# A change to a kernel

A Trainium2 kernel in raw Bass. Each change is traced through the code before it is run; then its result is given, and at the end why.

## The inputs

From the reference program:

~~~python
D_MODEL = 1024
BATCH = 1
SEQ = 256
DEPTH = 1
CHUNK = 64
CONV_CH = D_MODEL // 2
CONV_WIDTH = 31
RET_HEADS = 8
RET_DV = (D_MODEL // 2) // RET_HEADS
RET_DK = RET_DV // 2
D_MIX = CONV_CH + RET_HEADS * RET_DV
N_MEM = 256
XATTN_HEADS = 4
XATTN_HEAD_DIM = D_MODEL // XATTN_HEADS
D_FF = 4 * D_MODEL
ROPE_BASE = 10000.0
EPS = 1e-6
IN_SPLITS = (CONV_CH, CONV_CH, RET_HEADS * RET_DK, RET_HEADS * RET_DK, RET_HEADS * RET_DV, RET_HEADS * RET_DV)
D_IN = sum(IN_SPLITS)
BRANCH_WIDTH = D_MODEL // 2
N_BRANCHES = 3
SB_HEADS = 8
SB_HEAD_DIM = BRANCH_WIDTH // SB_HEADS
SB_BLOCK = 128
SGU_LEN = 128
SGU_GROUPS = 4
SGU_GROUP_DIM = BRANCH_WIDTH // SGU_GROUPS
CONV_WIDTH_2 = 3
MEM_TOKENS = 256
XA_HEADS = 4
XA_HEAD_DIM = D_MODEL // XA_HEADS
FFN_HIDDEN = ((8 * D_MODEL // 3 + 255) // 256) * 256
W_QKV = 3 * BRANCH_WIDTH
W_SGU = 2 * BRANCH_WIDTH
W_CONV = 3 * BRANCH_WIDTH
W_GATES = N_BRANCHES * D_MODEL
IN_COLS = W_QKV + W_SGU + W_CONV + W_GATES
def setup_inputs(seed=0):
    out = dict(first_inputs(seed))
    for name, value in second_inputs(seed + 1).items():
        if name != "x":
            out[name + "_2"] = value
    return out
def setup_inputs(seed=0):
    import zlib
    import numpy as np
    out = dict(_drawn_inputs(seed))
    spreads = {}
    factors = {'conv_ln_w': 4.416,
     'conv_ln_b': 5.527,
     'ret_gn_w': 5.472,
     'norm_xattn_w': 8.0,
     'norm_mem_w': 8.0,
     'norm_mix_g_2': 2.737,
     'sgu_ln_g_2': 8.0,
     'sgu_ln_b_2': 8.0,
     'b_spatial_2': 8.0,
     'norm_xa_g_2': 8.0,
     'mem_norm_g_2': 8.0,
     'norm_ffn_g_2': 14.987,
     'final_g_2': 8.046,
     'norm_mlp_w': 3.385}
    for name, (base, spread) in spreads.items():
        noise = np.random.default_rng([zlib.crc32(name.encode()), seed]).standard_normal(out[name].shape)
        drawn = base * np.exp(spread * noise) if base else spread * noise
        out[name] = __import__('jax').numpy.asarray(drawn.astype(out[name].dtype))
    for name, factor in factors.items():
        out[name] = (out[name] * factor).astype(out[name].dtype)
    return out
~~~

## The kernel

This version passes the check below. Parts that the changes do not touch are left out, as marked.

~~~python
from contextlib import ExitStack
import numpy as np
import concourse.bass as bass
from concourse import mybir
F32 = mybir.dt.float32
F32R = mybir.dt.float32r
I32 = mybir.dt.int32
ACT = mybir.ActivationFunctionType
ALU = mybir.AluOpType
AX_X = mybir.AxisListType.X
P = 128
D = 1024
S = 256
TB = S // P
KD = D // P
HALF = D // 2
NMEM = 256
EPS = 1e-6
LN_EPS = 1e-5
SLAB = 2048
RING = 4
# ... lines 22 to 52 left out
I_SBQK = I_FF1 + 4 * G1
# ... lines 54 to 56 left out
I_FF2 = I_OUT2 + 12
N_SLABS = I_FF2 + 3 * G2
# ... lines 59 to 71 left out
    before = [i - RING if i >= RING else None for i in range(N_SLABS)]
    return place, uses, before
PLACE, USES, BEFORE = slab_places()
ROW_OF = {"conv_b": 0, "conv_ln_w": 4, "conv_ln_b": 8, "ret_gn_w": 12, "conv_w_2": 16}
# ... lines 76 to 79 left out
TAPS_FIRST = 9
# ... lines 81 to 86 stand in the diff
          "w_branch_2", "w_out_2", "w_q_xa_2", "w_k_xa_2", "w_v_xa_2", "w_o_xa_2",
          "w_gate_ffn_2", "w_up_ffn_2", "w_down_ffn_2", "final_g_2"]
def ff2_gate(g):
    return I_FF2 if g == 0 else I_FF2 + 3 * g - 1
# ... lines 91 to 100 left out
def build(nc, a, out):
    with ExitStack() as ctx:
# ... lines 103 to 107 left out
        def new(name, shape, dt=F32):
# ... lines 109 to 111 left out
        w_ring = new("w_ring", [P, RING, SLAB])
        w_lo = at("w_lo", [P, RING, SLAB], 0, F32R)
        w_hi = new("w_hi", [P, RING, SLAB], F32R)
        xh = new("xh", [P, KD, S], F32R)
        xl = new("xl", [P, KD, S], F32R)
# ... lines 117 to 129 left out
        xn = new("xn", [P, TB, D])
# ... lines 131 to 136 left out
        ones = new("ones", [P, P])
        later = new("later", [P, P])
        earlier = new("earlier", [P, P])
# ... lines 140 to 150 left out
        x_raw = at("x_raw", [P, KD, S], xn0)
# ... lines 152 to 175 left out
        c_sq = at("c_sq", [P, 4, S], t0)
# ... lines 177 to 184 left out
        hg_sq = at("hg_sq", [P, TB, D], t0)
        ff_h = at("ff_h", [P, 4, S], split0, F32R)
        ff_l = at("ff_l", [P, 4, S], split0 + D, F32R)
# ... lines 188 to 201 left out
        y_h = [at("ya_h", [P, 4, S], xn0, F32R), at("yb_h", [P, 4, S], split0, F32R),
               at("yc_h", [P, 4, S], split0 + 2 * D, F32R)]
        y_l = [at("ya_l", [P, 4, S], xn0 + D, F32R), at("yb_l", [P, 4, S], split0 + D, F32R),
               at("yc_l", [P, 4, S], split0 + 3 * D, F32R)]
        used = [0]
        def stats(n):
            used[0] += n
# ... lines 209 to 215 stand in the diff
        r_mean, r_var, r_y, r_t = stats(16), stats(16), stats(16), stats(16)
        bn6, bn2 = stats(6 * TB), stats(2 * TB)
        ps = ctx.enter_context(nc.psum_tensor("ps", [P, 8, 512], F32))
        def tok(b):
            return ps[:, b, :]
        def feat(b):
            return ps[:, 4 + b, :]
        def blocks(x):
            return x.rearrange("p (t n) -> p t n", n=S)
        def sem(name):
# ... lines 226 to 232 stand in the diff
        x_loaded = [sem("x_loaded0"), sem("x_loaded1")]
# ... lines 234 to 239 left out
        fill, const_ready, tables_ready, dist_set = sem("fill"), sem("const_ready"), sem("tables_ready"), sem("dist_set")
        ws_masked, pad3_ready = sem("ws_masked"), sem("pad3_ready")
        act_step, dve_step = sem("act_step"), sem("dve_step")
        norm_sq, norm_xn, norm_t, norm_hi, norm_lo = (sem(f"norm_{x}") for x in ("sq", "xn", "t", "hi", "lo"))
# ... lines 244 to 253 left out
        k_ready, v_ready = sem("k_ready"), sem("v_ready")
# ... lines 255 to 260 stand in the diff
        relu_ready, relu_sq, ff_hi, ff_lo = sem("relu_ready"), sem("relu_sq"), sem("ff_hi"), sem("ff_lo")
# ... lines 262 to 268 left out
        last_sq, y_ready, out_lead, out_tail, stored = (sem(x) for x in ("last_sq", "y_ready", "out_lead", "out_tail", "stored"))
        u_scaled = sem("u_scaled")
        gain_product, last_gain = sem("gain_product"), sem("last_gain")
        block = ctx.enter_context(nc.Block())
        UPD = {I_OUT1: 0, I_O1: 1, I_FF1: 2, I_OUT2: 3, I_O2: 4, I_FF2: 5}
        @block.sync
        def _(sp):
            def load(i, src, step=0, wait_step=0):
                s = PLACE[i]
                if BEFORE[i] is not None:
                    sp.wait_ge(slab_used, BEFORE[i] + 1 + wait_step)
                dst = w_ring[:, s, :].rearrange("p (k n) -> p k n", n=src.shape[2])
                sp.dma_start(dst, src).then_inc(w_loaded[s], 16)
            def panel_a(w, col, n=256):
                return w.rearrange("(k p) n -> p k n", p=P)[:, :, col:col + n]
            def rows_b_form(w, row, col=0, n=D, nk=2):
                return w[row:row + nk * P, col:col + n].rearrange("(k p) n -> p k n", p=P)
            w_in = a["w_in"]
# ... lines 287 to 298 stand in the diff
            load(I_CONV + 3, panel_a(w_in, HALF + 256))
            sp.dma_start(mem_tok[:, :, :], a["mem"].rearrange("a (t p) d -> p (a t) d", p=P)).then_inc(mem_loaded, 16)
            sp.dma_start(ws_t[:, :, :], a["w_spatial_t"].rearrange("g s t -> s g t")).then_inc(ws_loaded, 16)
            for j in range(2):
                load(I_QK + j, rows_b_form(w_in, 512 * j, 2 * HALF, HALF, 4))
# ... lines 304 to 371 left out
            load(i + 1, wu[:, :, 256 * (G2 - 1):256 * G2])
# ... lines 373 to 382 stand in the diff
            def load_gain(n):
                if n > 0:
                    pool.wait_ge(gain_used, n)
# ... lines 386 to 391 stand in the diff
            pool.wait_ge(fill, 3)
            pool.affine_select(out=ident[:, :], in_=ident[:, :], compare_op=ALU.not_equal, fill=1.0, base=0,
                               pattern=[[-1, P]], channel_multiplier=1).then_inc(const_ready, 1)
            pool.iota(dist_i[:, :], pattern=[[1, S]], base=0, channel_multiplier=-1).then_inc(tables_ready, 1)
# ... lines 396 to 409 stand in the diff
            pool.wait_ge(rv_ready, 2)
# ... lines 411 to 419 left out
        def _(pe):
            def mm3(o, left, right, first, last):
                (lh, ll), (rh, rl) = left, right
                pe.matmul(o, lh, rh, start=first, stop=False)
                pe.matmul(o, lh, rl, start=False, stop=False)
                return pe.matmul(o, ll, rh, start=False, stop=last)
            def slab(i, n):
                s = PLACE[i]
                return tuple(w[:, s, :].rearrange("p (k n) -> p k n", n=n) for w in (w_hi, w_lo))
            def form_a(i, banks, xt, n=256, step=0, ready=None, low_ready=None):
                if i > 1:
                    pe.wait_ge(lo_done, weight_count(i) + step)
                wh, wl = slab(i, n)
                nk = SLAB // n
# ... lines 434 to 442 stand in the diff
                        o = feat(banks[b // 2])[:, (b % 2) * S:(b % 2 + 1) * S]
                        if low_ready and b == 0:
                            pe.matmul(o, wh[:, k, c], xt[0][:, k, :], start=k == 0, stop=False)
                            pe.matmul(o, wl[:, k, c], xt[0][:, k, :], start=False, stop=False)
                            low_ready(k)
                            mm = pe.matmul(o, wh[:, k, c], xt[1][:, k, :], start=False, stop=k == nk - 1)
                        else:
                            mm = mm3(o, (wh[:, k, c], wl[:, k, c]), (xt[0][:, k, :], xt[1][:, k, :]), k == 0, k == nk - 1)
                mm.then_inc(slab_used, 1)
            def form_b_rows(i, k0, xt, tbs, first, last, step=0, n=D, kks=None):
                pe.wait_ge(lo_done, weight_count(i) + step)
                wh, wl = slab(i, n)
                nk = SLAB // n
                for kk in kks or range(nk):
                    for tb in tbs:
                        t = slice(tb * P, (tb + 1) * P)
                        for half in range(n // HALF):
                            c = slice(half * HALF, (half + 1) * HALF)
# ... lines 461 to 472 stand in the diff
                for j in range(2):
                    ready(order[j])
                    if second and j == 0:
                        form_b_rows(i0, 2 * order[0], xt, (0,), True, False)
                        second()
                        form_b_rows(i0, 2 * order[0], xt, (1,), True, False).then_inc(slab_used, 1)
                    else:
                        form_b_rows(i0 + j, 2 * order[j], xt, (0, 1), j == 0, False).then_inc(slab_used, 1)
                for j in (2, 3):
                    ready(order[j])
                    mm = form_b_rows(i0 + j, 2 * order[j], xt, (0,), False, j == 3)
                mm.then_inc(tb0_done, 1)
                form_b_rows(i0 + 2, 2 * order[2], xt, (1,), False, False, kks=(0,))
                between()
                form_b_rows(i0 + 2, 2 * order[2], xt, (1,), False, False, kks=(1,)).then_inc(slab_used, 1)
                form_b_last(i0 + 3, 2 * order[3], xt, (0, 1), 0, True).then_inc(half_done, 1)
                form_b_last(i0 + 3, 2 * order[3], xt, (0, 1), 1, True).then_inc(slab_used, 1)
            def form_b_half(i0, bank, xt, between=None):
                for j in range(2):
                    pe.wait_ge(lo_done, weight_count(i0 + j))
                    wh, wl = slab(i0 + j, HALF)
# ... lines 494 to 502 left out
            def memory_transpose(n, src, ms):
                pe.wait_ge(norm_xn, 2 * n + 2)
                for m in ms:
# ... lines 506 to 511 left out
                    mm.then_inc(slab_used if n == N_MEM2 and m == 3 else norm_t, 1)
            def normed(n):
                pe.wait_ge(norm_lo, KD * (n + 1))
            def raw_transpose(n, tb, upd=None):
                first = {bank: k1 for bank, k0, k1 in raw_pieces(n, 0)}
                for m, (bank, k0, k1) in enumerate(raw_pieces(n, tb)):
                    if upd is not None:
                        pe.wait_ge(h_updated, 6 * upd + 2 * tb + m + 1)
                    if tb == 1 and bank in first:
                        pe.wait_ge(raw_lo, 16 * (n - R_XA) + first[bank])
                    for k in range(k0, k1):
                        mm = pe.transpose(ps[:, bank, (k - k0) * P:(k - k0 + 1) * P], h[:, tb, k * P:(k + 1) * P], ident[:, :])
                    mm.then_inc(raw_t, 1)
# ... lines 525 to 531 stand in the diff
                mm.then_inc(row_t, 1)
            k_done, v_done = ((k1_lo, 1), (k2_lo, 4)), ((v1_lo, 4), (v2_lo, 4))
            def x_attention(b, i_q, i_o, ready, between):
                def scores(hd):
                    pe.wait_ge(xq_ready, 4 * b + hd + 1)
                    pe.wait_ge(*k_done[b])
                    for tb in range(TB):
                        u = TB * hd + tb
                        if u >= 4:
                            pe.wait_ge(xexp_ready, 8 * b + u - 3)
# ... lines 542 to 546 left out
                def turn(hd):
                    for tb in range(TB):
                        u = TB * hd + tb
                        pe.wait_ge(xp_ready, 8 * b + u + 1)
                        for m in range(2):
                            mm = pe.transpose(feat(hd)[:, m * S + tb * P:m * S + (tb + 1) * P],
                                              prob[:, u % 4, m * P:(m + 1) * P], ident[:, :])
                    mm.then_inc(xp_t, 1)
# ... lines 555 to 568 left out
                turn(0)
                form_a(i_q + 3, (3,), (xh, xl))
                scores(2)
                values(0)
# ... lines 573 to 579 stand in the diff
                        turn(3)
                        values(2)
# ... lines 582 to 590 stand in the diff
            form_a(3, (3,), x_t)
            pe.wait_ge(row_ready, 1)
            form_b_half(I_QK, 0, x_t)
# ... lines 594 to 664 left out
            ret_transpose()
# ... lines 666 to 672 stand in the diff
            for tb in range(TB):
                for c in range(4):
                    mm = pe.matmul(feat(3 - 2 * tb)[:, 0:P], ones[:, :], c_acc[:, c, tb * P:(tb + 1) * P], start=c == 0, stop=c == 3)
# ... lines 676 to 678 left out
            form_b_rows(I_OUT1, 2 * OUT1_ORDER[0], x_t, (0,), True, False)
# ... lines 680 to 686 stand in the diff
            spread(ROW_CONV, feat(2))
            form_b_rows(I_OUT1 + 1, 2 * OUT1_ORDER[1], x_t, (0, 1), False, False).then_inc(slab_used, 1)
            pe.wait_ge(conv_lo, 1)
            for j in (2, 3):
                mm = form_b_rows(I_OUT1 + j, 2 * OUT1_ORDER[j], x_t, (0,), False, j == 3)
            mm.then_inc(tb0_done, 1)
# ... lines 693 to 695 left out
            form_b_rows(I_OUT1 + 2, 2 * OUT1_ORDER[2], x_t, (1,), False, False, kks=(1,)).then_inc(slab_used, 1)
            form_b_last(I_OUT1 + 3, 2 * OUT1_ORDER[3], x_t, (0, 1), 0, True).then_inc(half_done, 1)
            form_b_last(I_OUT1 + 3, 2 * OUT1_ORDER[3], x_t, (0, 1), 1, True).then_inc(slab_used, 1)
# ... lines 699 to 836 left out
            def glu_out(i, done, first=False, step=0):
                pe.wait_ge(glu_lo, done)
                form_b_rows(i, 0, (ff_h, ff_l), (0, 1), first, False, step=step).then_inc(slab_used, 1)
# ... lines 840 to 851 left out
            form_b_rows(N_SLABS - 2, 0, (ff_h, ff_l), (0,), False, False)
            pe.wait_ge(glu_lo, G2)
            form_b_rows(N_SLABS - 1, 2, (ff_h, ff_l), (0,), False, True).then_inc(tb0_done, 1)
# ... lines 855 to 861 stand in the diff
            def after(ins):
                count[0] += 1
                ins.then_inc(act_step, 1)
                act.wait_ge(act_step, count[0])
            def hi(i, turn=0):
                s = PLACE[i]
                act.wait_ge(w_loaded[s], 16 * (USES[i] + 1 + (s == 0)) + 16 * turn)
                act.activation(w_hi[:, s, :], w_ring[:, s, :], ACT.Copy).then_inc(hi_done, 1)
            def norm_square(src, tb, use, junk=None):
                if use + tb > 0:
                    act.wait_ge(norm_sq, 2 * use + tb)
                act.activation(xn[:, tb, :] if junk is None else junk, src[:, tb, :], ACT.Square,
                               accum_out=sq_sum[:, 2 * use + tb:2 * use + tb + 1]).then_inc(norm_sq, 1)
# ... lines 875 to 884 left out
            def raw_split_hi(n, tb, which=range(4)):
                for m, (bank, k0, k1) in enumerate(raw_pieces(n, tb)):
# ... lines 887 to 889 left out
                    for k in range(k0, k1):
                        act.activation(xh[:, k, tb * P:(tb + 1) * P], ps[:, bank, (k - k0) * P:(k - k0 + 1) * P], ACT.Copy,
                                       scale=cols_g[:, KD * n + k:KD * n + k + 1]).then_inc(raw_hi, 1)
            def row_copy(m, bank):
                act.wait_ge(row_t, m + 1)
                act.activation(r_row[:, 0, :], bank[:, 0:S], ACT.Copy).then_inc(row_ready, 1)
            def used_slab(i):
                act.wait_ge(slab_used, i + 1)
            def boundary(n, use, nxt):
# ... lines 899 to 902 left out
                hi(nxt + 2)
# ... lines 904 to 920 stand in the diff
                norm_square(h, tb, Q_MIX, c_acc[:, :, :].rearrange("p c t -> p (c t)"))
            hi(3)
            hi(4)
            row_copy(ROW_MIX, tok(0))
# ... lines 925 to 931 left out
            act.wait_ge(mix_lo, KD)
# ... lines 933 to 1016 left out
            for tb in range(TB):
                t = slice(tb * P, (tb + 1) * P)
                act.wait_ge(conv_normed, tb + 1)
                for c in range(4):
                    ins = act.activation(c_out[:, c, t], c_acc[:, c, t], ACT.Silu, bias=cols_a[:, ROW_OF["conv_ln_b"] + c:ROW_OF["conv_ln_b"] + c + 1],
                                         scale=cols_a[:, ROW_OF["conv_ln_w"] + c:ROW_OF["conv_ln_w"] + c + 1])
# ... lines 1023 to 1026 left out
            def x_attention(b, i_q, i_o):
# ... lines 1028 to 1030 left out
                def exps(hd):
                    for u in range(TB * hd, TB * hd + TB):
                        act.wait_ge(xmax_ready, 8 * b + u + 1)
                        act.activation(prob[:, u % 4, :], tok(u % 4)[:, 0:NMEM], ACT.Exp, bias=xneg[:, u:u + 1], scale=r_xa[:, u % TB:u % TB + 1],
                                       accum_out=xsum[:, u:u + 1]).then_inc(xexp_ready, 1)
                def p_t(hd):
# ... lines 1037 to 1039 left out
                    act.activation(probT_h[:, hd % 2, :, :], blocks(feat(hd)), ACT.Copy).then_inc(xp_hi, 1)
                def out_hi(hd):
                    act.wait_ge(xo_ready, 4 * b + hd + 1)
                    act.activation(xh[:, 2 * hd:2 * hd + 2, :], blocks(feat(hd)), ACT.Copy).then_inc(xo_hi, 1)
                q(0)
                q(1)
                hi(i_o)
                exps(0)
                hi(i_o + 1)
                q(2)
                p_t(0)
# ... lines 1051 to 1059 stand in the diff
                p_t(3)
                out_hi(2)
                hi(i_o + 3)
                out_hi(3)
            x_attention(0, I_Q1, I_O1)
            boundary(R_MLP, Q_MLP, I_FF1)
            def mlp1(g, first=False, splits=True):
                step = 0 if first else 4 * g
                two = 0 if first else 2 * g
                for c in range(2):
                    act.wait_ge(slab_used, I_FF1 + c + 1 + step)
# ... lines 1071 to 1074 left out
                    act.activation(ff_h[:, 2 * c:2 * c + 2, :], blocks(ff_r[:, c, :]), ACT.Square).then_inc(ff_hi, 1)
# ... lines 1076 to 1151 left out
            act.activation(y_h[1][:, :, :], ug[:, :, :], ACT.Copy).then_inc(yb_hi, 1)
            act.wait_ge(yc_ready, 2)
            act.activation(y_h[2][:, :, :], acc3[:, :, :], ACT.Copy).then_inc(yc_hi, 1)
            def merged_split(half):
                act.wait_ge(merge_done, 5 + half)
                act.activation(xh[:, 4 * half:4 * half + 4, :], merged[:, 4 * half:4 * half + 4, :], ACT.Copy).then_inc(merged_hi, 1)
            for n in range(BRANCHES):
                for half in range(2):
# ... lines 1160 to 1165 left out
                        sb_logs(2)
# ... lines 1167 to 1179 stand in the diff
                        hi(i + 5)
# ... lines 1181 to 1188 left out
            def glu(g, i, first=False, last=False, step=0, turn=0):
# ... lines 1190 to 1196 left out
                elif not first:
                    hi(nxt, turn)
                    hi(nxt + 1, turn)
                    act.wait_ge(slab_used, i + 3 + step)
                act.wait_ge(glu_ready, g + 1)
                act.activation(ff_h[:, 2:4, :] if last else ff_h[:, 0:2, :], blocks(ff_u[:, 0, :]), ACT.Copy).then_inc(glu_hi, 1)
                if not last:
                    hi(nxt + 2, turn)
            glu(0, I_FF2, first=True)
            glu(1, ff2_gate(1))
            with act.Fori(0, 2) as t:
                for c in range(2, 6):
# ... lines 1209 to 1221 stand in the diff
            def after(ins):
                count[0] += 1
                ins.then_inc(dve_step, 1)
                dve.wait_ge(dve_step, count[0])
            def lo(i, step=0):
                s = PLACE[i]
                dve.wait_ge(hi_done, weight_count(i) + step)
                dve.tensor_tensor(w_lo[:, s, :], w_ring[:, s, :], w_hi[:, s, :].bitcast(F32), ALU.subtract).then_inc(lo_done, 1)
# ... lines 1230 to 1259 left out
            def update(upd, last_slab, scale=None):
                def add(tb, part, parts):
                    if tb == 0:
                        dve.wait_ge(tb0_done, upd + 1)
                    elif 2 * part < parts:
                        dve.wait_ge(half_done, upd + 1)
                    else:
                        dve.wait_ge(slab_used, last_slab + 1)
                    n = D // parts
                    c = slice(part * n, (part + 1) * n)
                    new = tok(2 * tb + part * n // HALF)[:, part * n % HALF:part * n % HALF + n]
                    if scale is None:
                        ins = dve.tensor_tensor(h[:, tb, c], new, h[:, tb, c], ALU.add)
                    else:
                        ins = dve.scalar_tensor_tensor(h[:, tb, c], new, scale[:, tb:tb + 1], h[:, tb, c], ALU.mult, ALU.add)
                    ins.then_inc(h_updated, 1)
                def block(tb):
                    parts = 2 + 2 * tb
                    for part in range(parts):
                        add(tb, part, parts)
                return add, block
            def boundary(n, upd, last_slab, use, r, nxt):
                _, update_block = update(upd, last_slab)
# ... lines 1283 to 1290 left out
                if n == R_XA:
                    dve.wait_ge(k1_hi, 1)
                    dve.tensor_tensor(k_split[0][1][:, :, :], kT[:, :, :], k_split[0][0][:, :, :].bitcast(F32), ALU.subtract).then_inc(k1_lo, 1)
# ... lines 1294 to 1311 stand in the diff
            scales_on_diagonal(r_mix)
            lo(3)
            lo(4)
            def scaled_gate(j):
                dve.wait_ge(slab_used, 2 * j + 2)
# ... lines 1317 to 1469 left out
            dve.tensor_tensor(xl[:, 4:8, :], retT[:, :, :], xh[:, 4:8, :].bitcast(F32), ALU.subtract).then_inc(ret_lo, 1)
# ... lines 1471 to 1476 left out
            for tb in range(TB):
                t = slice(tb * P, (tb + 1) * P)
                dve.wait_ge(conv_mean, tb + 1)
                dve.scalar_tensor_tensor(c_acc[:, :, t], feat(3 - 2 * tb)[:, 0:P].unsqueeze(1).broadcast_to([P, 4, P]), -1.0 / HALF,
# ... lines 1481 to 1487 stand in the diff
            for tb in range(TB):
                t = slice(tb * P, (tb + 1) * P)
                dve.tensor_tensor(c_acc[:, :, t], c_acc[:, :, t], feat(2)[:, t].unsqueeze(1).broadcast_to([P, 4, P]), ALU.mult).then_inc(conv_normed, 1)
            lo(29)
            for tb in range(TB):
                t = slice(tb * P, (tb + 1) * P)
                dve.wait_ge(conv_hi, tb + 1)
                dve.tensor_tensor(xl[:, 0:4, t], c_out[:, :, t], xh[:, 0:4, t].bitcast(F32), ALU.subtract).then_inc(conv_lo, 1)
# ... lines 1496 to 1498 left out
            def x_attention(b, i_o):
# ... lines 1500 to 1509 left out
                def out_lo(hd):
                    dve.wait_ge(xo_hi, 4 * b + hd + 1)
                    f = slice(2 * hd, 2 * hd + 2)
                    dve.tensor_tensor(xl[:, f, :], blocks(feat(hd)), xh[:, f, :].bitcast(F32), ALU.subtract).then_inc(xo_lo, 1)
                def q_lo(j):
                    dve.wait_ge(xq_hi, 4 * b + j + 1)
                    f = slice(2 * j, 2 * j + 2)
                    dve.tensor_tensor(q_l[:, f, :], blocks(feat(j)), q_h[:, f, :].bitcast(F32), ALU.subtract).then_inc(xq_ready, 1)
                def p_lo(hd):
                    dve.wait_ge(xp_hi, 4 * b + hd + 1)
                    dve.tensor_tensor(probT_l[:, hd % 2, :, :], blocks(feat(hd)), probT_h[:, hd % 2, :, :].bitcast(F32), ALU.subtract).then_inc(xpT_ready, 1)
# ... lines 1521 to 1527 left out
                lo(i_o + 1)
                q_lo(2)
                p_lo(0)
                maxima(1)
                normalise(1)
# ... lines 1533 to 1541 stand in the diff
                lo(i_o + 2)
                p_lo(3)
                out_lo(2)
                lo(i_o + 3)
                out_lo(3)
# ... lines 1547 to 1569 left out
            _, update_block = update(UPD[I_FF1], I_SBQK - 1, r_mlp)
# ... lines 1571 to 1600 left out
            for tb in range(TB):
                dve.tensor_scalar(h[:, tb, :], xn[:, tb, :], r_f[:, tb:tb + 1], None, ALU.mult).then_inc(h_scaled, 1)
# ... lines 1603 to 1605 left out
            for j in range(2):
                dve.wait_ge(slab_used, I_ZU + j + 1)
# ... lines 1608 to 1612 left out
                m = earlier[:, :].unsqueeze(1).unsqueeze(1).broadcast_to([P, 2, 2, P])
                return dve.tensor_tensor(v, v, m, ALU.mult)
# ... lines 1615 to 1621 stand in the diff
                after(sb_mask(sb_m))
                dve.sem_inc(sb_pen, 1)
                dve.scalar_tensor_tensor(sb_e[:, :, :], z, 0.0, sb_l[:, :, :], ALU.min, ALU.subtract).then_inc(sb_z_read, 1)
            def sb_argument(p):
                dve.wait_ge(sb_cum, p + 1)
                dve.wait_ge(sb_z_read, p + 1)
                dve.tensor_tensor(sb_e[:, :, :], sb_e[:, :, :], ps[:, 2:4, 0:SB_COLS], ALU.subtract).then_inc(sb_arg, 1)
# ... lines 1629 to 1631 left out
            def sb_split(p):
                dve.wait_ge(sb_hi, p + 1)
                dve.tensor_tensor(y_l[0][:, p, :], tok(2)[:, 0:S], y_h[0][:, p, :].bitcast(F32), ALU.subtract).then_inc(sb_lo, 1)
# ... lines 1635 to 1712 left out
            def merged_split(half):
                dve.wait_ge(merged_hi, half + 1)
                f = slice(4 * half, 4 * half + 4)
                dve.tensor_tensor(xl[:, f, :], merged[:, f, :], xh[:, f, :].bitcast(F32), ALU.subtract).then_inc(merged_lo, 1)
            for n in range(BRANCHES):
                for half in range(2):
                    i = I_BR + 6 * n + 3 * half
                    r = 2 * n + half
                    for j in range(2):
                        dve.wait_ge(slab_used, i + j + 1)
# ... lines 1723 to 1727 left out
                    if r == 0:
                        sb_masked(1)
                        lo(i + 3)
# ... lines 1731 to 1738 stand in the diff
                    m = merged[:, 4 * half:4 * half + 4, :]
# ... lines 1740 to 1761 left out
            def glu(g, i, first=False, last=False, step=0):
# ... lines 1763 to 1772 left out
                dve.wait_ge(slab_used, i + 2 + step)
# ... lines 1774 to 1780 left out
                dve.tensor_tensor(ff_l[:, f, :], blocks(ff_u[:, 0, :]), ff_h[:, f, :].bitcast(F32), ALU.subtract).then_inc(glu_lo, 1)
                if not last:
                    lo(nxt + 2, step)
            glu(0, I_FF2, first=True)
            glu(1, ff2_gate(1))
            with dve.Fori(0, 2) as t:
# ... lines 1787 to 1818 stand in the diff
    nc = bacc.Bacc("TRN2", target_bir_lowering=False, num_devices=1)
# ... lines 1820 to 1834 left out
~~~

## The check

Each version is built for the chip and then run in the instruction-level simulator with its race detector on. The run must end, and the outputs must be finite and agree with the reference within bounds. A version can fail by a data race, a semaphore race, a deadlock, NaN or inf, wrong values, a read of memory that it has not written, or a refusal by the build. The simulator fills memory that was never written with NaN and refuses most reads of bytes that still belong to an earlier tile.

## Change 1, to the kernel above

~~~diff
--- before.py
+++ after.py
@@ -81,6 +81,8 @@
 OUT1_ORDER = (2, 3, 0, 1)
 C3_COLS = [(5 + w) * HALF + 256 * j for j in range(2) for w in (1, 2)] + [5 * HALF, 5 * HALF + 256]
 SB_START = I_ZV + 1
+LAST_PARTS = [[slice(0, HALF), slice(HALF, D)], [slice(0, HALF), slice(HALF, HALF + S), slice(HALF + S, D)]]
+LEAD = 640
 ARENA, ARENA_WORDS = 16512, 53184
 INPUTS = ["x", "mem", "positions", "w_in", "w_out", "xq_w", "xkv_w", "xo_w", "mlp_up_w", "mlp_down_w", "norm_f_w",
           "mem_2", "w_in_2", "sgu_ln_g_2", "sgu_ln_b_2", "b_spatial_2",
@@ -209,7 +211,8 @@
             assert used[0] <= 256
             return stat[:, used[0] - n:used[0]]
         sq_sum = stats(2 * 9)
-        sq_last = stats(4)
+        sq_last = stats(5)
+        warm = stats(1)
         nv, ny, nt = stats(2), stats(2), stats(2)
         r_mix, r_mem, r_mem2, r_xa, r_mlp, r_f, r_mix2, r_ff2 = (stats(2) for _ in range(8))
         xmax, xneg, xsum, xinv = stats(8), stats(8), stats(8), stats(8)
@@ -226,7 +229,8 @@
             return ctx.enter_context(nc.semaphore(name))
         w_loaded = [sem(f"w_loaded{s}") for s in range(RING)]
         hi_done, lo_done, slab_used = sem("hi_done"), sem("lo_done"), sem("slab_used")
-        chunk_loaded = [sem(f"chunk_loaded{m}") for m in range(3)]
+        chunk_loaded = [sem(f"chunk_loaded{m}") for m in range(4)]
+        ones_set = sem("ones_set")
         part_hi, part_lo = sem("part_hi"), sem("part_lo")
         second_loaded = sem("second_loaded")
         mix_hi, mix_lo, cols_loaded, ws_loaded = (sem(x) for x in ("mix_hi", "mix_lo", "cols_loaded", "ws_loaded"))
@@ -255,6 +259,7 @@
         k1_hi, k1_lo, v1_lo, k2_lo, v2_lo = (sem(x) for x in ("k1_hi", "k1_lo", "v1_lo", "k2_lo", "v2_lo"))
         xq_hi, xp_hi = sem("xq_hi"), sem("xp_hi")
         tb0_done, half_done, h_updated = sem("tb0_done"), sem("half_done"), sem("h_updated")
+        quarter_done = sem("quarter_done")
         xq_ready, xs_ready, xmax_ready, xexp_ready = sem("xq_ready"), sem("xs_ready"), sem("xmax_ready"), sem("xexp_ready")
         xp_ready, xp_t, xpT_ready = sem("xp_ready"), sem("xp_t"), sem("xpT_ready")
         xo_ready, xo_hi, xo_lo = sem("xo_ready"), sem("xo_hi"), sem("xo_lo")
@@ -287,12 +292,16 @@
             ring0, ring1 = (w_ring[:, s, :].rearrange("p (k n) -> p k n", n=256) for s in range(2))
             x_t = a["x_t"].rearrange("(k p) t -> p k t", p=P)
             sp.dma_start(cols[:, :], a["cols"]).then_inc(cols_loaded, 16)
+            lead, rest = slice(0, P), slice(P, 2 * P)
             for m in range(4):
-                k, loaded = slice(2 * m, 2 * m + 2), w_loaded[0] if m == 3 else chunk_loaded[m]
-                sp.dma_start(x_raw[:, k, :], x_t[:, k, :]).then_inc(loaded, 16)
-                sp.dma_start(ring0[:, k, :], panel_a(w_in, 0)[:, k, :]).then_inc(loaded, 16)
-            sp.dma_start(ring1[:, 0:4, :], panel_a(w_in, HALF)[:, 0:4, :]).then_inc(second_loaded, 16)
-            sp.dma_start(ring1[:, 4:8, :], panel_a(w_in, HALF)[:, 4:8, :]).then_inc(w_loaded[1], 16)
+                k = slice(2 * m, 2 * m + 2)
+                sp.dma_start(x_raw[:, k, :], x_t[:, k, :]).then_inc(chunk_loaded[m], 16)
+                sp.dma_start(ring0[:, k, lead], panel_a(w_in, 0, P)[:, k, :]).then_inc(chunk_loaded[m], 16)
+            for m in range(2):
+                k = slice(4 * m, 4 * m + 4)
+                sp.dma_start(ring0[:, k, rest], panel_a(w_in, P, P)[:, k, :]).then_inc(w_loaded[0], 16)
+            sp.dma_start(ring1[:, :, lead], panel_a(w_in, HALF, P)).then_inc(second_loaded, 16)
+            sp.dma_start(ring1[:, :, rest], panel_a(w_in, HALF + P, P)).then_inc(w_loaded[1], 16)
             load(I_CONV + 2, panel_a(w_in, 256))
             for tb in range(TB):
                 sp.dma_start(h[:, tb, :], a["x"][0, tb * P:(tb + 1) * P, :]).then_inc(x_loaded[tb], 16)
@@ -373,10 +382,8 @@
             load(i + 2, wd[:, 2 * G2 - 4:2 * G2 - 2, :])
             load(N_SLABS - 1, wd[:, 2 * G2 - 2:2 * G2, :])
             for tb in range(TB):
-                for half in range(2):
-                    c = slice(half * HALF, (half + 1) * HALF)
-                    sp.wait_ge((out_lead, out_tail)[half], tb + 1)
-                    sp.dma_start(out[0, tb * P:(tb + 1) * P, c], xn[:, tb, c]).then_inc(stored, 16)
+                sp.wait_ge(out_lead, tb + 1)
+                sp.dma_start(out[0, tb * P:(tb + 1) * P, 0:LEAD], xn[:, tb, 0:LEAD]).then_inc(stored, 16)
             sp.wait_ge(stored, 16 * 2 * TB)
         @block.gpsimd
         def _(pool):
@@ -386,6 +393,7 @@
                 w = a[GAIN_ROWS[n]]
                 w = w if len(w.shape) == 1 else w.squeeze(0)
                 pool.dma_start(gain[:, :], w.partition_broadcast(P)).then_inc(gain_loaded, 16)
+            pool.memset(ones[:, :], 1.0).then_inc(ones_set, 1)
             pool.memset(ident[:, :], 0.0).then_inc(fill, 1)
             pool.memset(later[:, :], 1.0).then_inc(fill, 1)
             pool.memset(earlier[:, :], 1.0).then_inc(fill, 1)
@@ -396,14 +404,13 @@
             for f in range(ROPE_HALF):
                 pool.memset(freq[:, f:f + 1], float(INV_FREQ[f])).then_inc(tables_ready, 1)
             pool.memset(u_pad[:, :, 0:CONV_W - 1], 0.0).then_inc(tables_ready, 1)
-            pool.memset(ones[:, :], 1.0).then_inc(const_ready, 1)
             pool.wait_ge(x_loaded[1], 16)
             pool.dma_start(pos_i[:, :], a["positions"].rearrange("a (t p) -> p (a t)", p=P), allow_slow_non_contiguous=True).then_inc(pos_loaded, 16)
             pool.affine_select(out=later[:, :], in_=later[:, :], compare_op=ALU.is_gt, fill=0.0, base=0,
                                pattern=[[-1, P]], channel_multiplier=1).then_inc(const_ready, 1)
             pool.affine_select(out=earlier[:, :], in_=earlier[:, :], compare_op=ALU.is_gt, fill=0.0, base=0,
                                pattern=[[1, P]], channel_multiplier=-1).then_inc(const_ready, 1)
-            pool.wait_ge(const_ready, 4)
+            pool.wait_ge(const_ready, 3)
             pool.wait_ge(ws_loaded, 16)
             pool.memset(ws_t[CHUNK:P, :, 0:CHUNK], 0.0).then_inc(ws_masked, 1)
             pool.wait_ge(ws_masked, 1)
@@ -434,9 +441,11 @@
                 for b in range(n // P):
                     for k in range(nk):
                         if i == 0 and b == 0 and k % 2 == 0:
-                            pe.wait_ge(*((lo_done, 1) if k == 6 else (part_lo, k // 2 + 1)))
-                        if i == 1 and b == 0 and k % 4 == 0:
-                            pe.wait_ge(*((lo_done, 2) if k else (part_lo, 4)))
+                            pe.wait_ge(part_lo, k // 2 + 1)
+                        if i == 0 and b == 1 and k % 4 == 0:
+                            pe.wait_ge(*((lo_done, 1) if k else (part_lo, 5)))
+                        if i == 1 and k == 0:
+                            pe.wait_ge(*((lo_done, 2) if b else (part_lo, 6)))
                         if ready and b == 0:
                             ready(k)
                         c = slice(b * P, (b + 1) * P)
@@ -461,12 +470,12 @@
                             mm = mm3(tok(2 * tb + half) if n == D else None, (xt[0][:, k0 + kk, t], xt[1][:, k0 + kk, t]),
                                      (wh[:, kk, c], wl[:, kk, c]), first and kk == 0, last and kk == nk - 1)
                 return mm
-            def form_b_last(i, k0, xt, kks, half, last, step=0):
+            def form_b_last(i, k0, xt, kks, half, last, step=0, cut=slice(0, HALF)):
                 pe.wait_ge(lo_done, weight_count(i) + step)
                 wh, wl = slab(i, D)
-                c = slice(half * HALF, (half + 1) * HALF)
+                c = slice(half * HALF + cut.start, half * HALF + cut.stop)
                 for kk in kks:
-                    mm = mm3(tok(2 + half), (xt[0][:, k0 + kk, P:S], xt[1][:, k0 + kk, P:S]), (wh[:, kk, c], wl[:, kk, c]),
+                    mm = mm3(tok(2 + half)[:, cut], (xt[0][:, k0 + kk, P:S], xt[1][:, k0 + kk, P:S]), (wh[:, kk, c], wl[:, kk, c]),
                              False, last and kk == kks[-1])
                 return mm
             def form_b(i0, xt, order, ready, between, second=None):
@@ -525,7 +534,8 @@
             def raw_ready(n):
                 return [lambda k, done=done: pe.wait_ge(done, 16 * (n - R_XA) + 9 + k) for done in (raw_hi, raw_lo)]
             def spread(m, bank):
-                pe.wait_ge(const_ready, 2)
+                pe.wait_ge(ones_set, 1)
+                pe.wait_ge(const_ready, 1)
                 for tb in range(TB):
                     pe.wait_ge(diag_ready, 2 * m + tb + 1)
                     mm = pe.matmul(bank[:, tb * P:(tb + 1) * P], ones[:, :], diag[:, tb, :], start=True, stop=True)
@@ -573,7 +583,6 @@
                 turn(1)
                 scores(3)
                 values(1)
-                turn(2)
                 pe.wait_ge(xexp_ready, 8 * b + 6)
                 def head(s):
                     if s == 1:
@@ -582,9 +591,12 @@
                     if s == 2:
                         values(3)
                     pe.wait_ge(xo_lo, 4 * b + s + 1)
-                form_b(i_o, (xh, xl), range(4), head, between, lambda: pe.wait_ge(xexp_ready, 8 * (b + 1)))
+                def second():
+                    turn(2)
+                    pe.wait_ge(xexp_ready, 8 * (b + 1))
+                form_b(i_o, (xh, xl), range(4), head, between, second)
             x_t, m_t = (xh, xl), (mem_h, mem_l)
-            form_a(0, (0,), x_t, ready=lambda k: pe.wait_ge(mix_lo, k + 1))
+            form_a(0, (0,), x_t, ready=lambda k: pe.wait_ge(mix_hi, k + 1), low_ready=lambda k: pe.wait_ge(mix_lo, k + 1))
             form_a(1, (1,), x_t)
             form_a(2, (2,), x_t)
             spread(ROW_MIX, tok(0))
@@ -666,7 +678,7 @@
             pe.wait_ge(s_dec_ready, RET_HEADS)
             for j in range(4):
                 form_b_rows(I_V2 + j, 2 * j, m2_t, (0, 1), j == 0, j == 3).then_inc(slab_used, 1)
-            pe.wait_ge(const_ready, 4)
+            pe.wait_ge(const_ready, 3)
             pe.wait_ge(conv_step, 4 * CONV_W)
             pe.wait_ge(ret_ready, 1)
             pe.wait_ge(k2_lo, 4)
@@ -680,7 +692,7 @@
             pe.wait_ge(conv_squared, 2)
             for tb in range(TB):
                 for c in range(4):
-                    mm = pe.matmul(feat(0)[:, tb * P:(tb + 1) * P], c_sq[:, c, tb * P:(tb + 1) * P], ones[:, :], start=c == 0, stop=c == 3)
+                    mm = pe.matmul(feat(0)[:, tb:tb + 1], c_sq[:, c, tb * P:(tb + 1) * P], ones[:, 0:1], start=c == 0, stop=c == 3)
             mm.then_inc(conv_var, 1)
             pe.wait_ge(v2_lo, 4)
             form_b_rows(I_OUT1, 2 * OUT1_ORDER[0], x_t, (1,), True, False).then_inc(slab_used, 1)
@@ -855,7 +867,8 @@
             form_b_last(N_SLABS - 2, 0, (ff_h, ff_l), (0, 1), 0, False)
             form_b_last(N_SLABS - 1, 2, (ff_h, ff_l), (0, 1), 0, True).then_inc(half_done, 1)
             form_b_last(N_SLABS - 2, 0, (ff_h, ff_l), (0, 1), 1, False).then_inc(slab_used, 1)
-            form_b_last(N_SLABS - 1, 2, (ff_h, ff_l), (0, 1), 1, True).then_inc(slab_used, 1)
+            form_b_last(N_SLABS - 1, 2, (ff_h, ff_l), (0, 1), 1, False, cut=slice(0, S)).then_inc(quarter_done, 1)
+            form_b_last(N_SLABS - 1, 2, (ff_h, ff_l), (0, 1), 1, True, cut=slice(S, HALF)).then_inc(slab_used, 1)
         @block.scalar
         def _(act):
             count = [0]
@@ -904,17 +917,25 @@
                 for tb in range(TB):
                     norm_square(h, tb, use)
                 hi(nxt + 3)
+            act.wait_ge(ones_set, 1)
+            act.activation(warm, ones[:, 0:1], ACT.Copy)
             act.wait_ge(cols_loaded, 16)
+            ring, high = ([w[:, s, :].rearrange("p (k n) -> p k n", n=256) for s in range(2)] for w in (w_ring, w_hi))
+            lead, rest = slice(0, P), slice(P, 2 * P)
             for m in range(4):
-                act.wait_ge(w_loaded[0] if m == 3 else chunk_loaded[m], 32)
+                act.wait_ge(chunk_loaded[m], 32)
+                q = slice(2 * m, 2 * m + 2)
+                act.activation(high[0][:, q, lead], ring[0][:, q, lead], ACT.Copy).then_inc(part_hi, 1)
                 for k in (2 * m, 2 * m + 1):
                     act.activation(xh[:, k, :], x_raw[:, k, :], ACT.Copy, scale=cols_g[:, KD * R_MIX + k:KD * R_MIX + k + 1]).then_inc(mix_hi, 1)
-                q = slice(SLAB // 4 * m, SLAB // 4 * (m + 1))
-                act.activation(w_hi[:, 0, q], w_ring[:, 0, q], ACT.Copy).then_inc(hi_done if m == 3 else part_hi, 1)
+            act.wait_ge(w_loaded[0], 32)
             for m in range(2):
-                q = slice(SLAB // 2 * m, SLAB // 2 * (m + 1))
-                act.wait_ge(*((w_loaded[1], 16) if m else (second_loaded, 16)))
-                act.activation(w_hi[:, 1, q], w_ring[:, 1, q], ACT.Copy).then_inc(hi_done if m else part_hi, 1)
+                q = slice(4 * m, 4 * m + 4)
+                act.activation(high[0][:, q, rest], ring[0][:, q, rest], ACT.Copy).then_inc(hi_done if m else part_hi, 1)
+            act.wait_ge(second_loaded, 16)
+            act.activation(high[1][:, :, lead], ring[1][:, :, lead], ACT.Copy).then_inc(part_hi, 1)
+            act.wait_ge(w_loaded[1], 16)
+            act.activation(high[1][:, :, rest], ring[1][:, :, rest], ACT.Copy).then_inc(hi_done, 1)
             hi(2)
             for tb in range(TB):
                 act.wait_ge(x_loaded[tb], 16)
@@ -1051,9 +1072,9 @@
                 exps(1)
                 q(3)
                 p_t(1)
+                out_hi(0)
                 exps(2)
                 exps(3)
-                out_hi(0)
                 out_hi(1)
                 p_t(2)
                 hi(i_o + 2)
@@ -1167,13 +1188,14 @@
                     for j in range(2):
                         act.wait_ge(gate_in, 2 * r + j + 1)
                         act.activation(sig2[:, 2 * j:2 * j + 2, :], sig2[:, 2 * j:2 * j + 2, :], ACT.Sigmoid).then_inc(gate_ready, 1)
+                        if r == 5 and j == 0:
+                            hi(i + 3)
                         if 0 < r < 5:
                             early(i + j)
                             hi(i + j + 3)
                             beside(i + j)
                     if r == 5:
                         merged_split(0)
-                        hi(i + 3)
                         hi(i + 4)
                     early(i + 2)
                     if r < 5:
@@ -1209,13 +1231,14 @@
                     glu(4 * t + c, ff2_gate(c), step=12 * t, turn=3 * t)
             glu(G2 - 1, ff2_gate(G2 - 1), last=True)
             for tb in range(TB):
-                for half in range(2):
-                    act.wait_ge(h_updated, 6 * UPD[I_FF2] + 2 * tb + half + 1)
-                    c = slice(half * HALF, (half + 1) * HALF)
-                    act.activation(hg_sq[:, tb, c], h[:, tb, c], ACT.Square, accum_out=sq_last[:, 2 * tb + half:2 * tb + half + 1]).then_inc(last_sq, 1)
+                for part, c in enumerate(LAST_PARTS[tb]):
+                    act.wait_ge(h_updated, 6 * UPD[I_FF2] + 2 * tb + part + 1)
+                    act.activation(hg_sq[:, tb, c], h[:, tb, c], ACT.Square, accum_out=sq_last[:, 2 * tb + part:2 * tb + part + 1]).then_inc(last_sq, 1)
                 act.wait_ge(y_ready, tb + 1)
-                act.wait_ge(last_gain, 2 * tb + 2)
-                act.activation(xn[:, tb, HALF:], xn[:, tb, HALF:], ACT.Copy, scale=ny[:, tb:tb + 1]).then_inc(out_tail, 1)
+                act.wait_ge(last_gain, 2 + 3 * tb)
+                act.activation(xn[:, tb, LEAD:], xn[:, tb, LEAD:], ACT.Copy, scale=ny[:, tb:tb + 1]).then_inc(out_tail, 1)
+                act.wait_ge(out_tail, tb + 1)
+                act.dma_start(out[0, tb * P:(tb + 1) * P, LEAD:], xn[:, tb, LEAD:]).then_inc(stored, 16)
         @block.vector
         def _(dve):
             count = [0]
@@ -1294,18 +1317,23 @@
                 if n != R_XA:
                     lo(nxt + 3)
             dve.wait_ge(cols_loaded, 16)
+            ring, high, low = ([w[:, s, :].rearrange("p (k n) -> p k n", n=256) for s in range(2)] for w in (w_ring, w_hi, w_lo))
+            lead, rest = slice(0, P), slice(P, 2 * P)
             for m in range(4):
+                q = slice(2 * m, 2 * m + 2)
+                dve.wait_ge(part_hi, m + 1)
+                dve.tensor_tensor(low[0][:, q, lead], ring[0][:, q, lead], high[0][:, q, lead].bitcast(F32), ALU.subtract).then_inc(part_lo, 1)
                 for k in (2 * m, 2 * m + 1):
                     dve.wait_ge(mix_hi, k + 1)
                     dve.scalar_tensor_tensor(xl[:, k, :], x_raw[:, k, :], cols_g[:, KD * R_MIX + k:KD * R_MIX + k + 1],
                                              xh[:, k, :].bitcast(F32), ALU.mult, ALU.subtract).then_inc(mix_lo, 1)
-                q = slice(SLAB // 4 * m, SLAB // 4 * (m + 1))
-                dve.wait_ge(*((hi_done, 1) if m == 3 else (part_hi, m + 1)))
-                dve.tensor_tensor(w_lo[:, 0, q], w_ring[:, 0, q], w_hi[:, 0, q].bitcast(F32), ALU.subtract).then_inc(lo_done if m == 3 else part_lo, 1)
             for m in range(2):
-                q = slice(SLAB // 2 * m, SLAB // 2 * (m + 1))
-                dve.wait_ge(*((hi_done, 2) if m else (part_hi, 4)))
-                dve.tensor_tensor(w_lo[:, 1, q], w_ring[:, 1, q], w_hi[:, 1, q].bitcast(F32), ALU.subtract).then_inc(lo_done if m else part_lo, 1)
+                q = slice(4 * m, 4 * m + 4)
+                dve.wait_ge(*((hi_done, 1) if m else (part_hi, 5)))
+                dve.tensor_tensor(low[0][:, q, rest], ring[0][:, q, rest], high[0][:, q, rest].bitcast(F32), ALU.subtract).then_inc(lo_done if m else part_lo, 1)
+            for b, n in enumerate((lead, rest)):
+                dve.wait_ge(*((hi_done, 2) if b else (part_hi, 6)))
+                dve.tensor_tensor(low[1][:, :, n], ring[1][:, :, n], high[1][:, :, n].bitcast(F32), ALU.subtract).then_inc(lo_done if b else part_lo, 1)
             lo(2)
             token_scales(Q_MIX, r_mix)
             dve.wait_ge(const_ready, 1)
@@ -1481,7 +1509,7 @@
                                          c_acc[:, :, t], ALU.mult, ALU.add).then_inc(conv_centred, 1)
             lo(28)
             dve.wait_ge(conv_var, 1)
-            after(dve.tensor_scalar(nv, feat(0)[:, 0:P + 1:P], 1.0 / HALF, EPS, ALU.mult, ALU.add))
+            after(dve.tensor_scalar(nv, feat(0)[:, 0:TB], 1.0 / HALF, EPS, ALU.mult, ALU.add))
             rsqrt(nv, ny, nt)
             scales_on_diagonal(ny)
             dve.wait_ge(row_t, ROW_CONV + 1)
@@ -1533,9 +1561,9 @@
                 q_lo(3)
                 maxima(2)
                 p_lo(1)
+                out_lo(0)
                 maxima(3)
                 normalise(2)
-                out_lo(0)
                 normalise(3)
                 out_lo(1)
                 p_lo(2)
@@ -1615,7 +1643,7 @@
             z = ps[:, 0:2, 0:SB_COLS]
             def sb_penalty(p):
                 dve.wait_ge(sb_log, p + 1)
-                dve.wait_ge(const_ready, 4)
+                dve.wait_ge(const_ready, 3)
                 if p > 0:
                     dve.wait_ge(sb_cum, p)
                 after(dve.scalar_tensor_tensor(sb_m[:, :, :], z, 0.0, sb_l[:, :, :], ALU.max, ALU.add))
@@ -1731,8 +1759,8 @@
                         lo(i + 4)
                         sb_penalty(2)
                     if r == 5:
+                        lo(i + 3)
                         merged_split(0)
-                        lo(i + 3)
                         lo(i + 4)
                     dve.wait_ge(gate_ready, 2 * r + 2)
                     dve.wait_ge(slab_used, i + 3)
@@ -1787,32 +1815,45 @@
                 for c in range(2, 6):
                     glu(4 * t + c, ff2_gate(c), step=12 * t)
             glu(G2 - 1, ff2_gate(G2 - 1), last=True)
-            add, _ = update(UPD[I_FF2], N_SLABS - 1, r_ff2)
             dve.wait_ge(gain_loaded, 16 * (G_FINAL + 1))
             def column_rsqrt(v, y, t):
                 after(dve.tensor_scalar(y.bitcast(I32), v.bitcast(I32), -0.5, RSQRT_MAGIC, ALU.mult, ALU.add))
                 for three in (3.0, 12.0, 768.0):
                     after(dve.tensor_scalar(t, v, y, y, ALU.mult, ALU.mult))
                     after(dve.scalar_tensor_tensor(y, t, -three, y, ALU.add, ALU.mult))
-            def gained(tb, half):
-                c = slice(half * HALF, (half + 1) * HALF)
-                dve.wait_ge(h_updated, 6 * UPD[I_FF2] + 2 * tb + half + 1)
+            def last_add(tb, part):
+                c = LAST_PARTS[tb][part]
+                dve.wait_ge(*((tb0_done, UPD[I_FF2] + 1) if tb == 0 else ((half_done, UPD[I_FF2] + 1), (quarter_done, 1), (slab_used, N_SLABS))[part]))
+                new = tok(2 * tb + c.start // HALF)[:, c.start % HALF:c.start % HALF + c.stop - c.start]
+                dve.scalar_tensor_tensor(h[:, tb, c], new, r_ff2[:, tb:tb + 1], h[:, tb, c], ALU.mult, ALU.add).then_inc(h_updated, 1)
+            def gained(tb, part):
+                c = LAST_PARTS[tb][part]
+                dve.wait_ge(h_updated, 6 * UPD[I_FF2] + 2 * tb + part + 1)
                 dve.scalar_tensor_tensor(xn[:, tb, c], h[:, tb, c], -1.0 / 256, gain[:, c], ALU.mult, ALU.mult).then_inc(last_gain, 1)
             for tb in range(TB):
-                add(tb, 0, 2)
+                s = [sq_last[:, 2 * tb + part:2 * tb + part + 1] for part in range(3)]
+                v, y, t = nv[:, tb:tb + 1], ny[:, tb:tb + 1], nt[:, tb:tb + 1]
+                last_add(tb, 0)
                 if tb == 1:
                     gained(tb, 0)
-                add(tb, 1, 2)
+                last_add(tb, 1)
                 if tb == 0:
                     gained(tb, 0)
                 gained(tb, 1)
-                dve.wait_ge(last_sq, 2 * tb + 2)
-                v, y, t = nv[:, tb:tb + 1], ny[:, tb:tb + 1], nt[:, tb:tb + 1]
-                after(dve.scalar_tensor_tensor(v, sq_last[:, 2 * tb:2 * tb + 1], D * EPS, sq_last[:, 2 * tb + 1:2 * tb + 2], ALU.add, ALU.add))
+                if tb == 1:
+                    dve.wait_ge(last_sq, 2 * tb + 2)
+                    after(dve.scalar_tensor_tensor(v, s[0], D * EPS, s[1], ALU.add, ALU.add))
+                    last_add(tb, 2)
+                    gained(tb, 2)
+                    dve.wait_ge(last_sq, 2 * tb + 3)
+                    after(dve.tensor_tensor(v, v, s[2], ALU.add))
+                else:
+                    dve.wait_ge(last_sq, 2 * tb + 2)
+                    after(dve.scalar_tensor_tensor(v, s[0], D * EPS, s[1], ALU.add, ALU.add))
                 column_rsqrt(v, y, t)
                 dve.sem_inc(y_ready, 1)
-                dve.wait_ge(last_gain, 2 * tb + 2)
-                dve.tensor_scalar(xn[:, tb, 0:HALF], xn[:, tb, 0:HALF], y, None, ALU.mult).then_inc(out_lead, 1)
+                dve.wait_ge(last_gain, 2 + 3 * tb)
+                dve.tensor_scalar(xn[:, tb, 0:LEAD], xn[:, tb, 0:LEAD], y, None, ALU.mult).then_inc(out_lead, 1)
 def kernel(**inputs):
     import concourse.bacc as bacc
     from concourse.bass_utils import run_bass_kernel_spmd
~~~

### Trace

1. Hunks in order.
- LAST_PARTS and LEAD are new; sq_last grows to 5 and `warm` is added; chunk_loaded has 4; ones_set and quarter_done are new.
- Sync: slabs 0 and 1 load by column halves; the store takes 0:640.
- Pool: ones is set first, and const_ready totals 3.
- PE: form_a waits, `cut` in form_b_last, spread, turn(2) moved, conv_var one column wide, and the last slab cut in two.
- ACT: warm copy, opening order, out_hi(0), hi(i+3), last squares, tail store.
- DVE: opening order, conv_var read, out_lo(0), lo(i+3), last_add and the final loop.

2. Opening loads. Each chunk_loaded[m] gets x_raw and lead, 32, and ACT waits 32. w_loaded[0] gets two rest DMAs, 32, waited as 32. The later term `16 * (USES[i] + 1 + (s == 0))` still expects one extra on slot 0. w_loaded[1] gets 16 and second_loaded 16. All of these waits are for full totals, which the Trainium skill's DMA page asks for, since only the full count means the data has landed.

3. Opening counts. ACT gives part_hi 1..4 for the leads, 5 for rest m=0, hi_done 1 for rest m=1, part_hi 6 for slab 1 lead, hi_done 2. DVE waits these numbers in that order and mirrors them in part_lo 1..6 and lo_done 1, 2. PE slab 0, b=0: k=0 waits part_lo 1, k=6 waits 4. b=1: k=0 waits 5, k=4 waits lo_done 1. Slab 1: b=0 waits part_lo 6, b=1 waits lo_done 2. Each column half is split before it is read.

4. Could xh or xl be read early? `ready` waits mix_hi k+1 before the first product; `low_ready(k)` waits mix_lo k+1 before xt[1]. b=1 comes after k=7 of b=0, so all eight are there. DVE takes low[0] lead for m after part_hi m+1, then xl for 2m and 2m+1 after mix_hi; ACT supplies them in the same order. No cycle arises.

5. Constants. The increments left are ident, later and earlier: 3. The printed waits for 4 all become 3. spread needs ones and ident: ones_set 1 and const_ready 1. ACT's warm copy waits ones_set before reading ones[:, 0:1], and `warm` has no printed reader. Pool wait 3 follows all three increments. Closed for the printed lines.

6. conv_var. Stationary c_sq[:, c, 128 tokens], moving ones[:, 0:1], output [128,1] in feat(0) column tb. Start for tb=1 clears bank bits, but column 0 is already complete and its data stays. DVE reads feat(0)[:, 0:2] after one increment following both groups. The values match the old columns 0 and 128.

7. Attention, b=0. Is there a cycle with turn(2) in second()? PE does scores(3), values(1), waits xexp_ready 6, then head(0) waits xo_lo 1. ACT out_hi(0) needs values(0), issued before turn(1), and p_t(1) has already needed turn(1). DVE out_lo(0) follows p_lo(1) and precedes maxima(3). exps(2) needs maxima(2), earlier on DVE. normalise(2) then gives xp_ready 5 and 6, which turn(2) waits for. p_t(2) then waits xp_t 3; head(1) runs turn(3) later. No instruction waits on a later one. Banks: the first form_b_rows uses 0 and 1, freed by xexp_ready 6; banks 2 and 3 wait for 8; turn(2) uses bank 6, whose q(2) readers finished before scores(2). Closed.

8. r == 5. hi(i+3) moves between two sigmoids, lo(i+3) before merged_split(0). The load of i+3 already waits for the previous user of its slot. i+3 still precedes i+4 in hi_done and lo_done. DVE has left its j loop by then, so ACT's gate_in waits need nothing after lo(i+3). Closed.

9. Final counters. tb=0 has h_updated 31, 32 and last_gain 2. tb=1 has 33, 34, 35 and last_gain 5, which is 2 + 3. last_sq waits are 2, 4, 5. sq_last columns are 0,1 and 2,3,4. LEAD=640 cuts part 1 of tb=1, yet both scalers wait for last_gain 5 and the two column ranges are disjoint. ny is completed by `after` before y_ready.

10. Stores. Two sync and two ACT DMAs give 64, the awaited total. Sync waits out_lead, and ACT waits out_tail tb+1 before its own DMA. Nobody waits for a partial value of stored.

11. Last slab on PE. The first call writes `tok(2 + half)[:, cut]` with half=1, cut 0:256: ps bank 3, columns 0..255, 128 partitions, two kk and six matmuls, the last incrementing quarter_done to 1. The next call, cut 256:512, writes bank 3, columns 256..511. Its only wait is lo_done, already met, so it issues directly behind.

12. Its reader. DVE last_add(1, 1) has c = 512:768, waits `(quarter_done, 1)`, and reads tok(2 + 1)[:, 0:256], bank 3 on all four quadrants. Does anything keep the second six matmuls out of that read? DVE's wait for slab_used N_SLABS belongs to last_add(1, 2), later. PE has no wait on h_updated between its calls. So the PE write and the DVE read of bank 3 are unordered; only their columns are disjoint. The Trainium skill's PSUM page says that a TensorE write and a VectorE read of one bank and quadrant at once raise a collision, even at disjoint columns, and that guarding must be by bank.

13. Is the overlap reachable? DVE may be held by last_add(1, 0) and gained(1, 0), both released at half_done, before the bank 3 products start. Twelve matmuls for slab N_SLABS-2 and the first quarter lie between. DVE may thus be waiting when quarter_done rises, while six 256-column matmuls follow. The replaced update used half_done for bank 2 and slab_used for bank 3, keeping the bank boundary. This access drops it.

14. Weighing. Loads, splits, attention order and final counts close on their printed waits. The remaining finding is step 12: bank 3 is read by DVE while PE still writes it, with no ordering on any schedule. If the detector judges by bytes alone, columns 0..255 are ordered by quarter_done and the run would give right values. The forecast is a PSUM bank conflict, reported as a race, with that doubt kept.

Verdict before the run: it fails with a data race (chance of passing: 40 in 100).

### Result

The version failed with a data race.

~~~text
PsumBankConflict: PSUM bank conflict (core 0): DVE READ(ps) and the earlier PE WRITE(ps) both use PSUM bank 3, partitions 0-31, and nothing orders them: the earlier instruction is PE instruction #6222 and engine DVE is only synchronized with PE instructions through #6216.
Prior Instruction I-6133 :  PE Matmult out=[dt.float32@ps_set+1792:[[4096, 128], [1, 256]]] in=[dt.float32r@w_hi_51_set+3840:[[8192, 128], [1, 256]], dt.float32r@ff_l_119_set+896:[[1024, 128], [1, 128]]] start_tensor_calc=False stop_tensor_calc=True tile_size=(128, 128) tile_position=(0, 0)  update:S[slab_used]++1
Current Instruction I-8813 : DVE TensorScalarPtr wait:S[quarter_done]>=1 out=[dt.float32@h_60_set+1536:[[2048, 128], [1, 256]]] in=[dt.float32@ps_set+1536:[[4096, 128], [1, 256]], dt.float32@stat_70_set+45:[[256, 128], [1, 1]], dt.float32@h_60_set+1536:[[2048, 128], [1, 256]]] op0=AluOpType.mult reverse0=False op1=AluOpType.add reverse1=False apply_transpose=False is_tensor_scalar_addr=False is_scalar_tensor_tensor=True is_tensor_tensor_scan=False negate_second_output=False  update:S[h_updated]++1
~~~

## Trying a fix

Step 12 found it: I-8813 is `last_add(1, 1)`, released by `quarter_done`; I-6133, PE #6222, ends the 256:512 cut, while DVE knows PE only through #6216. The bank 3 read needs `slab_used` at `N_SLABS`; a wait on PE would only alternate the engines, so the cut goes.

~~~diff
--- before.py
+++ after.py
@@ -260,5 +260,4 @@
         xq_hi, xp_hi = sem("xq_hi"), sem("xp_hi")
         tb0_done, half_done, h_updated = sem("tb0_done"), sem("half_done"), sem("h_updated")
-        quarter_done = sem("quarter_done")
         xq_ready, xs_ready, xmax_ready, xexp_ready = sem("xq_ready"), sem("xs_ready"), sem("xmax_ready"), sem("xexp_ready")
         xp_ready, xp_t, xpT_ready = sem("xp_ready"), sem("xp_t"), sem("xpT_ready")
@@ -868,6 +867,5 @@
             form_b_last(N_SLABS - 1, 2, (ff_h, ff_l), (0, 1), 0, True).then_inc(half_done, 1)
             form_b_last(N_SLABS - 2, 0, (ff_h, ff_l), (0, 1), 1, False).then_inc(slab_used, 1)
-            form_b_last(N_SLABS - 1, 2, (ff_h, ff_l), (0, 1), 1, False, cut=slice(0, S)).then_inc(quarter_done, 1)
-            form_b_last(N_SLABS - 1, 2, (ff_h, ff_l), (0, 1), 1, True, cut=slice(S, HALF)).then_inc(slab_used, 1)
+            form_b_last(N_SLABS - 1, 2, (ff_h, ff_l), (0, 1), 1, True).then_inc(slab_used, 1)
         @block.scalar
         def _(act):
@@ -1824,5 +1822,5 @@
             def last_add(tb, part):
                 c = LAST_PARTS[tb][part]
-                dve.wait_ge(*((tb0_done, UPD[I_FF2] + 1) if tb == 0 else ((half_done, UPD[I_FF2] + 1), (quarter_done, 1), (slab_used, N_SLABS))[part]))
+                dve.wait_ge(*((tb0_done, UPD[I_FF2] + 1) if tb == 0 else (half_done, UPD[I_FF2] + 1) if part == 0 else (slab_used, N_SLABS)))
                 new = tok(2 * tb + c.start // HALF)[:, c.start % HALF:c.start % HALF + c.stop - c.start]
                 dve.scalar_tensor_tensor(h[:, tb, c], new, r_ff2[:, tb:tb + 1], h[:, tb, c], ALU.mult, ALU.add).then_inc(h_updated, 1)
~~~

Both DVE reads of bank 3 now follow the last matmul there, and bank 2 stays behind `half_done`. The `slab_used` total is unchanged because the removed call raised only `quarter_done`. The three h updates, squares and gains keep their counts 35, 5 and 5, and PE gains no wait, so no cycle is added. What remains is a second fault in left-out lines that this race hid, or one in the tail store. Chance of passing: 86 in 100.

The patched version passed the check.

The pass confirms that bank 3 is free of the conflict once both DVE reads wait for `slab_used` at `N_SLABS`; it was not run on a chip. The patch cures the fault. It gives up the early read of columns 512:768 under the last six matmuls: parts 1 and 2 of tb=1 are now released together. The `cut` argument of `form_b_last` is left without a printed caller. No other printed place needs mending.

## Why change 1 failed

The deciding rule, from the Trainium skill's PSUM page, is that two engines on one bank and quadrant must be ordered, even at disjoint columns. The replaced `update` kept it by reading bank 3 after `slab_used`.

A chip would be harmed too when the accesses overlap: the page gives `PSUM_COLLISION` and mostly wrong data for the reader, and six matmuls directly follow the increment that releases DVE.

The trace in hindsight. The forecast of failure was right. Steps 11 and 12 decided it, and step 13 rightly names the lost boundary.

The result settles step 14's doubt, "If the detector judges by bytes alone": it judges by bank and partitions. Step 12's "guarding must be by bank" is the simple form of the rule, which goes by bank and quadrant; here both accesses cover all four quadrants, so the finding stands. Recounted and sound for the failing version: `h_updated` 33 to 35, `last_gain` 5, `last_sq` 2, 4, 5, `stored` 64 and six matmuls per quarter.

Step 7 rests partly on left-out lines: the increments in `normalise` and the waits in `p_t`. The patched version leaves the opening loads, attention order and stores as they were, and it passed. No second fault showed.

To carry over. When a last accumulation is cut into column pieces with a semaphore each so that another engine can read early, check that the pieces lie in different PSUM banks or different quadrants. Columns released in a bank and quadrant that PE still writes are not safe to read before its last write there, unless PE waits for the read before it writes there again.
